# A change to a kernel

A Trainium2 kernel in raw Bass. Each change is traced through the code before it is run; then its result is given, and at the end why.

## The inputs

From the reference program:

~~~python
D_MODEL = 1024
BATCH = 1
SEQ = 512
DEPTH = 1
CHUNK = 64
POOL_WIDTH = D_MODEL // 2
POOL_GROUPS = 4
POOL_GROUP_DIM = POOL_WIDTH // POOL_GROUPS
POOL_WINDOWS = (2, 4, 8, 16)
CONV_WIDTH = D_MODEL // 2
CONV_K = 31
D_FF = 4 * D_MODEL
IN_COLS = POOL_WIDTH + 2 * CONV_WIDTH + 2 * D_MODEL
EPS = 1e-6
NSA_HEADS = 8
NSA_KV_GROUPS = 2
NSA_HPG = NSA_HEADS // NSA_KV_GROUPS
NSA_HEAD_DIM = 64
N_NSA_BRANCH = 3
CMP_LEN = 32
CMP_STRIDE = 16
CMP_HIDDEN = 128
SLC_LEN = 64
SLC_TOPK = 16
WINDOW = 512
Q_BLOCK = 128
FORCE_SCORE = 1.0e4
GLA_HEADS = 4
GLA_DK = 64
GLA_DV = 128
GLA_GATE_RANK = 16
GLA_GATE_TAU = 16.0
GLA_CHUNK = 64
ROPE_THETA = 500000.0
ROPE_DIM = NSA_HEAD_DIM // 4
D_FF_2 = (8 * D_MODEL + 3 * 256 - 1) // (3 * 256) * 256
NEG_INF = -1e30
NSA_Q_COLS = NSA_HEADS * NSA_HEAD_DIM
NSA_KV_COLS = N_NSA_BRANCH * 2 * NSA_KV_GROUPS * NSA_HEAD_DIM
NSA_GATE_COLS = NSA_HEADS * N_NSA_BRANCH
GLA_QK_COLS = GLA_HEADS * GLA_DK
GLA_V_COLS = GLA_HEADS * GLA_DV
def setup_inputs(seed=0):
    out = dict(first_inputs(seed))
    for name, value in second_inputs(seed + 1).items():
        if name != "x":
            out[name + "_2"] = value
    return out
def setup_inputs(seed=0):
    import zlib
    import numpy as np
    out = dict(_drawn_inputs(seed))
    spreads = {}
    factors = {'conv_b': 2.851,
     'conv_ln_b': 5.95,
     'norm_mix_2': 6.48,
     'cmp_pe_k_2': 8.0,
     'cmp_pe_v_2': 38.038,
     'cmp_k_w1_2': 3.97,
     'cmp_k_w2_2': 4.038,
     'gla_gate_b_2': 5.708,
     'gla_norm_2': 8.0,
     'norm_ffn_2': 17.057}
    for name, (base, spread) in spreads.items():
        noise = np.random.default_rng([zlib.crc32(name.encode()), seed]).standard_normal(out[name].shape)
        drawn = base * np.exp(spread * noise) if base else spread * noise
        out[name] = jnp.asarray(drawn.astype(out[name].dtype))
    for name, factor in factors.items():
        out[name] = (out[name] * factor).astype(out[name].dtype)
    return out
~~~

## The kernel

This version passes the check below. Parts that the changes do not touch are left out, as marked.

~~~python
import itertools
import numpy as np
import concourse.bass as bass
from concourse import mybir
from contextlib import ExitStack
P = 128
T = 512
D = 1024
KT = D // P
TT = T // P
POOL_G = 4
CONV_K = 31
# ... lines 13 to 77 left out
def build(nc, a, out):
# ... lines 79 to 81 left out
    def at(name, shape, dt, kb):
        return nc.alloc_sbuf_tensor_at(name, [P] + shape, dt, offset=16512 + int(kb * KB))
# ... lines 84 to 91 left out
    CB = 96
    IDENT = at("ident", [P], f32, CB)
# ... lines 94 to 103 left out
    SB = 105
    SQ = [at(f"sq{i}", [T], f32, SB + 2 * i) for i in range(2)]
    HS = [at(f"h_now{i}", [T], f32, SB + 4 + 2 * i) for i in range(2)]
    SQA, RS, RSTD = (at(n, [T], f32, SB + 8 + 2 * j) for j, n in enumerate(("sq_sum", "root", "rstd")))
    ROOTR, RSTDR = at("root_rows", [P], f32, SB + 10), at("rstd_rows", [P], f32, SB + 10.5)
# ... lines 109 to 126 left out
    SG = [at(f"glu_tanh{i}", [T], f32, SB + 4 + 2 * i) for i in range(2)]
# ... lines 128 to 132 left out
    MRAW = [at(f"mlp_raw{i}", [KT, SLAB], f32, kb) for i, kb in enumerate((64, R1 + 56, 48))]
    MLO = [at(f"mlp_lo{i}", [KT, SLAB], f32r, kb) for i, kb in enumerate((64, R1 + 56, 48))]
    MHI = [at(f"mlp_hi{i}", [KT, SLAB], f32r, kb) for i, kb in enumerate((72, 56))]
    MSUM = [at(f"mlp_sums{i}", [3, 4, P], f32, kb) for i, kb in enumerate((80, R1 + 82))]
    MSUML = [at(f"mlp_sums_lo{i}", [3, 4, P], f32r, kb) for i, kb in enumerate((80, R1 + 82))]
    MSUMH = [[at(f"mlp_sums_hi{i}", [2, 4, P], f32r, kb), at(f"mlp_last_sum_hi{i}", [1, 4, P], f32r, kb2)]
             for i, (kb, kb2) in enumerate(((86, 90), (SB + 8, R1 + 64)))]
# ... lines 140 to 143 left out
    RL = [at(f"relu{i}", [T], f32, SB + 4 + 2 * i) for i in range(2)]
    SMRAW, SMW = at("small_raw", [KT, P], f32, SB + 4), at("small_hi_and_lo", [KT, P], f32r, R1 + 82)
    PAIR32 = at("identity_pair", [32], f32, CB + 3.5)
    UHI, ULO = at("u_hi", [KT, T], f32r, R1), at("u_lo", [KT, T], f32r, R1 + 16)
    FF = [at(f"f_now{i}", [T], f32, SB + 2 * i) for i in range(2)]
    G = [nc.alloc_psum_tensor(f"gemm{i}", [P, T], f32) for i in range(4)]
    M = [nc.alloc_psum_tensor(f"misc{i}", [P, T], f32) for i in range(4)]
    ctx = ExitStack()
    sems = {}
    def S(name):
        if name not in sems:
            sems[name] = ctx.enter_context(nc.semaphore(name))
        return sems[name]
# ... lines 157 to 219 left out
    def lo_of(s):
        return EARLY_LO[EARLY[s]] if s in EARLY else MLO[(s - ML) % 3] if in_mlp(s) else WLO[SLOT[s]]
    def f_hi(t):
        return FHI[:, t % F_RING, :] if t < 5 * F_RING else FHI_END[:, t - 5 * F_RING, :]
    def f_lo(t):
        return FLO[:, t % F_RING, :] if t < 5 * F_RING else FLO_END[:, t - 5 * F_RING, :]
    UP_ORDER = (1, 6, 7, 5, 2, 4, 3)
    UP_JOINS = 9
    UP_U2, UP_U3, UP_U4, UP_C22, UP_C11, UP_C21, UP_RELU0, UP_C12, UP_RELU1 = range(1, 10)
    def up_done(u, p):
        return S("products"), 7 * (u - FIRST7) + UP_ORDER.index(p) + 1
    def up_joined(u, n):
        return S("joined"), UP_JOINS * (u - FIRST7) + n
    def up_copied(u):
        return S("copied"), u - FIRST7 + 1
    def up_bank(u, p):
        return M[(7 * (u - FIRST7) + UP_ORDER.index(p)) % 4]
    def up_read(u, p):
        return up_copied(u) if p == 1 else up_joined(u, {6: UP_U2, 7: UP_U3, 5: UP_C22, 2: UP_C11, 4: UP_C21, 3: UP_C12}[p])
    def up_part(sem, u, n):
        return S(sem), 3 * (u - FIRST7) + n
    def part(t, s):
        return t[:, 0:6, :] if s >= PH["fdown2"][0] else t[:]
    def col(name, j=0, h=False):
        return PV[:, ROW0[name] + j:ROW0[name] + j + 1]
    def tiles(ap):
        return ap.rearrange("(k p) c -> p k c", p=P)
    w_in, w_po, w_co, w_o = (tiles(a[n][0]) for n in ("w_in", "w_pool_out", "w_conv_out", "w_o"))
    w_up, w_down = tiles(a["w_up"][0]), tiles(a["w_down"][0])
    ds = bass.ds
    block = ctx.enter_context(nc.Block())
    CONST_DMAS = 7
    def small_groups(t, c0):
        return [t[:, :, 0:64].rearrange("p k (a x) -> p k a x", x=32)[:, :, :, c0:c0 + 16], t[:, :, 64 + 2 * c0:96 + 2 * c0]]
    ONEB, GTH, GATES = at("one", [1], f32, CB + 8), at("gate_tanh_small", [TT, 24], f32, CB + 8.125), at("gates", [TT, 24], f32, CB + 8.5)
    EL = at("gla_chunk_decay", [2, TT], f32, CB + 8.875)
    W1 = [at(f"cmp_w1_{i}", [16, P], f32, R1 + 8 * i) for i in range(2)]
    A = at("gla_attn", [GLA_H, T], f32, R1 + 16)
    OSB = at("gla_out", [GLA_H, T], f32, R1 + 16)
    RG = at("gla_gate", [GLA_H, T], f32, R1 + 24)
    QG, KG = at("q_gla", [2, T], f32, R1 + 32), at("k_gla", [2, T], f32, R1 + 36)
    VG = at("v_gla", [TT, GLA_H, GLA_DV], f32, R1 + 40)
    CUM, SMALL = at("log_decay", [2, T], f32, R1 + 48), at("lr_and_gates", [T], f32, R1 + 52)
    LEVM = at("level_masks", [LEVELS + 1, P], mybir.dt.uint8, R1 + 54)
    LEV32 = at("level_masks32", [LEVELS + 1, P], f32, R1 + 55)
    QL, KL = at("q_level", [2, T], f32, R1 + 55), at("k_level", [2, T], f32, R1 + 59)
    QLS, KLS = [at("q_level_even", [2, T], f32, R1), QL], [at("k_level_even", [2, T], f32, R1 + 4), KL]
    KG_TURNED = KLS[0][:, :, T // 2:T].rearrange("p j (r n) -> p j r n", n=P)
    RESET = at("chunk_start", [T], f32, R1 + 59)
    RS4 = at("gla_roots", [T], f32, R1 + 56)
    SQH = [SQ[0][:], SQ[1][:], KL[:, 0, :], KL[:, 1, :]]
    ONE32 = at("one_32nd", [P], f32, CB + 6.5)
    ST = at("gla_state", [2, 3, GLA_DV], f32, R1 + 63)
    KTOK = at("k_tokens", [TT, GLA_H * GLA_DK], f32, SB + 4)
    VS = [at(f"v_stage{i}", [T], f32, SB + 10 + 2 * i) for i in range(2)]
    QR, QT = at("q_raw", [4, T], f32, R1 + 66), at("q_rope", [4, T], f32, R1 + 32)
    KR, VT = at("k_rope", [2, T], f32, R1 + 74), at("v_tokens", [2, TT, P], f32, R1 + 78)
    RAWC = at("kv_cmp_raw", [2, T], f32, R1 + 82)
    RK = at("k_swapped", [2, T], f32, SB + 10)
    COS, SIN = at("cos", [T], f32, SB + 8), at("sin", [T], f32, R1 + 86)
    OBHI, OBLO = at("ob_hi", [4, T], f32r, R1 + 40), at("ob_lo", [4, T], f32r, R1 + 48)
    WINDOWS_DONE = (0 + 1 + 2 + 3) + (N_UP - FIRST7) + 3 + 16
    ZP = at("cmp_windows", [2, 16, 2 * 32], f32, R1 + 48)
    PES = at("cmp_positions_swapped", [2, 16], f32, R1 + 58)
    VBD = at("v_cmp_blocks", [2, 4 * HD], f32, R1 + 82)
    W2 = [at(f"cmp_w2_{i}", [HD], f32, CB + 6 + 0.25 * i) for i in range(2)]
    HT, HX = at("cmp_tanh", [P], f32, R1 + 64.5), at("cmp_hidden", [P], f32, R1 + 65)
    HXT, KC = at("cmp_hidden_T", [4, 32], f32, R1 + 65.5), at("k_cmp", [32], f32, R1 + 60)
# ... lines 288 to 293 stand in the diff
    FS = [at(f"o_factor{i}", [2], f32, R1 + 86.5 + 0.0625 * i) for i in range(2)]
    OAHI, OALO = at("oa_hi", [4, T], f32r, R1 + 66), at("oa_lo", [4, T], f32r, R1 + 56)
    AHI, ALO = at("ffn_in_hi", [8, 4, T // 2], f32r, R1), at("ffn_in_lo", [8, 4, T // 2], f32r, R1 + 32)
    ASUM = at("ffn_in_sums", [4, 4, T // 2], f32, R1 + 48)
    FRAW = [at(f"ffn_raw{i}", [KT, SLAB], f32, kb) for i, kb in enumerate((R1 + 64, 48, 64))]
    FLO_ = [at(f"ffn_lo{i}", [KT, SLAB], f32r, kb) for i, kb in enumerate((R1 + 64, 48, 64))]
    FHI_ = [at(f"ffn_hi{i}", [KT, SLAB], f32r, kb) for i, kb in enumerate((56, 72))]
    FSUM = [at(f"ffn_sums{i}", [3, 4, P], f32, kb) for i, kb in enumerate((R1 + 72, 80))]
    FSUML = [at(f"ffn_sums_lo{i}", [3, 4, P], f32r, kb) for i, kb in enumerate((R1 + 72, 80))]
    FSUMH = [at(f"ffn_sums_hi{i}", [3, 4, P], f32r, kb) for i, kb in enumerate((R1 + 78, 88))]
    XGN, FUP = at("x_gained_pair", [2, T], f32, R1 + 72), at("ffn_up", [2, T], f32, R1 + 84)
    FGATE = at("ffn_gate", [2, T], f32, SB + 4)
    JP1, JU2, JU3, JU4 = (at(n, [T // 2], f32, kb) for n, kb in (("copy_p1", 86), ("join_u2", 87), ("join_u3", 94), ("join_u4", 95)))
    ACTH, ACTL = at("ffn_act_hi", [KT, T], f32r, 16), at("ffn_act_lo", [KT, T], f32r, 32)
    OTK = at("out_tokens", [TT, D], f32, R1)
    XG = at("x_gained", [KT, T], f32, R1 + 16)
    ROOT_TOK, RSTD_TOK = at("out_root", [TT], f32, SB + 12), at("out_rstd", [TT], f32, SB + 12.5)
    SQE = at("end_squares", [2, T], f32, R1 + 82)
    END, HALF = PH["fdown_end"][2], T // 2
    GE = [G[(END + q) % 4] for q in range(4)]
    OUT_BANKS = [M[0], M[1], M[2], GE[0], GE[1], M[0], M[1], M[2]]
    OUT_AT = [1, 2, 3, 4, 5, 7, 6, 8]
    MEAN_BANKS = [M[3], GE[2]]
    X_BANKS = G + M[1:4] + [G[2]]
    X_ORDER = (2, 0, 1, 3, 4, 5, 6, 7)
    read = [S(f"misc_read{i}") for i in range(4)]
    STEPS = 8 * TT
    SCORE = [M[0:2], G[2:4]]
    PT_BANK = [(2, 2)] * (STEPS - 2) + [(2, 0)] * 2
    GATE_AHEAD, GATE_FIRST, GATE_LAST = 5, 17, 16
    SHARES = [0] + list(itertools.accumulate(2 if s and s % 8 == 0 else 1 for s in range(STEPS)))
    GATE_DONE = [GATE_FIRST + (8 * 24 - GATE_FIRST - GATE_LAST) * n // SHARES[-1] for n in SHARES]
    BLOCK_STEP = [next((n for n in range(STEPS) if GATE_DONE[n + 1] >= 24 * (bl + 1)), STEPS) for bl in range(8)]
    A_OUT_STEP = [n + 2 if n % 8 == 6 else n + 1 for n in BLOCK_STEP]
    H2, F2 = 7 * KT, 4 * KT
    SIDE = [slice(0, HALF), slice(HALF, T)]
    FFN_ROOT, FFN_RSTD = 5, 3
    SF, N_W = PH["fgate0"][0], 11
    W_SLAB = [PH[f"fgate{w}"][0] - SF for w in range(N_W)]
    SEVENS = [W_SLAB[w] + n for w in range(1, N_W) for n in range(2) if w + n != 2 or n == 0]
    GATE_N, UP_N = [[SEVENS.index(W_SLAB[w] + n) for w in range(2, N_W)] for n in range(2)]
    GATE_N, UP_N = [None, 0] + GATE_N, [None, None] + UP_N
    JOINS_TO = [sum(7 if x in UP_N else 8 for x in range(n)) for n in range(len(SEVENS))]
    SEVEN_OF = {f_: n for n, f_ in enumerate(SEVENS)}
    SPLIT_AT = [SF + sum(3 if x in SEVEN_OF else 1 for x in range(f_)) for f_ in range(N_SLABS - SF + 1)]
    TILE_HI_AT, SUMS_HI_AT = (5, 6, 7, 8, 10, 11, 13, 14), (9, 12, 15, 16)
    UP7 = N_UP - FIRST7
    PRODUCTS_0, JOINED_0, COPIED_0, SUMMED_0, PARTS_0, GAINED_0 = 7 * UP7, UP_JOINS * UP7, UP7, 3 * UP7, 4, KT
    PART_OF = {1: 1, 7: 1, 5: 2, 6: 2, 4: 2, 2: 3, 3: 3}
    LEFT_OF = {1: 0, 2: 2, 4: 3, 5: 4, 6: 5, 7: 6, 3: 7}
    ORDER = (1, 6, 7, 5, 2, 4, 3)
    U2_AT, U3_AT, U4_AT, C22_AT, C11_AT, C21_AT, C12_AT, SCALED_AT = range(1, 9)
    def done_at(n, p):
        return 7 * n + ORDER.index(p) + 1
    def joined_at(n, x):
        return S("joined"), JOINED_0 + JOINS_TO[n] + x
    def p_bank(n, p):
        return M[(done_at(n, p) - 1) % 4]
    def p_read(n, p):
        return (S("copied"), COPIED_0 + n + 1) if p == 1 else joined_at(n, {6: U2_AT, 7: U3_AT, 5: C22_AT, 2: C11_AT, 4: C21_AT, 3: C12_AT}[p])
    def sums_of(n):
        return FSUM[(n + 1) % 2], FSUMH[(n + 1) % 2], FSUML[(n + 1) % 2]
    def slab_done(f_):
        return (S("products"), PRODUCTS_0 + 7 * (SEVEN_OF[f_] + 1)) if f_ in SEVEN_OF else (S("block_full"), BLOCKS_BEFORE[SF + f_ + 1])
    ffn_raw_ready = [S("up_raw_ready1"), raw_ready[0], raw_ready[1]]
    def ffn_raw_full(f_):
        n = f_ % 3
        before = ring_pieces(n - 1, SF - 1) if n else 32 * (1 + len(range(1, N_ML, 3)))
# ... lines 362 to 513 left out
    def _(pe):
        def gemm(s, m, kts, col0, hi, lo, ready=None):
            pe.wait_ge(evac[m % 4], m // 4 + 1)
            bank, first = G[m % 4], True
            for n, kt in enumerate(kts):
                if ready:
                    ready(n)
                for w, x in ((hi_of, hi), (hi_of, lo), (lo_of, hi)):
                    last = n == len(kts) - 1 and w is lo_of
                    mm = nc.tensor.matmul(bank[:], w(s)[:, kt, col0:col0 + P], x(n), start=first, stop=last)
# ... lines 524 to 572 left out
        def mean_rows(src, start, stop, bank=M[0]):
            for j in range(TT):
                mm = nc.tensor.matmul(bank[32 * j:32 * j + 32, 0:P], INV[1024][:, 0:32], src[:, j * P:(j + 1) * P], start=start, stop=stop)
            return mm
        def spread_rstd(bank, n):
            pe.wait_ge(S("rows_inverted"), n)
            for j in range(TT):
                mm = nc.tensor.matmul(bank[:, j * P:(j + 1) * P], SEL[:, j:j + 1].broadcast_to([P, P]), RSTDR[:], start=True, stop=True)
# ... lines 581 to 655 left out
        def end_by_halves(name, hi, lo, q, first, last):
            s, m = PH[name][0] + 3, PH[name][2] + 6 + q % 2
            bank = G[m % 4] if q < 2 else M[q]
            if first == 0 and q < 2:
                pe.wait_ge(evac[m % 4], m // 4 + 1)
            for n in range(first, last):
                w, x = ((hi_of, hi), (hi_of, lo), (lo_of, hi))[n % 3]
                mm = nc.tensor.matmul(bank[:, 0:HALF], w(s)[:, n // 3, P * (q % 2):P * (q % 2) + P], x(n // 3)[:, SIDE[q // 2]],
# ... lines 664 to 674 left out
        def half_spread(half, bank):
            rows = slice(64 * half, 64 * half + 64)
            for j in range(2):
                mm = nc.tensor.matmul(bank[:, j * P:(j + 1) * P], SEL[rows, 2 * half + j:2 * half + j + 1].broadcast_to([64, P]),
# ... lines 679 to 744 left out
        def up_product(u, p):
# ... lines 746 to 752 left out
            for pair in range(4):
                (ah, al), (bh, bl) = left(p, pair), up_right(u, p, pair)
                for n, (w, x) in enumerate(((bh, ah), (bh, al), (bl, ah))):
                    mm = nc.tensor.matmul(up_bank(u, p)[:, 0:HALF], w, x, start=pair == 0 and n == 0, stop=pair == 3 and n == 2)
# ... lines 757 to 812 left out
        misc = [Count(x) for x in read]
        def take(b):
            if misc[b].n or misc[b].extra:
                misc[b].wait(pe)
            misc[b].n += 1
            return M[b]
# ... lines 819 to 862 left out
        b1 = take(1)
# ... lines 864 to 867 left out
        for j in range(2):
            rows = slice(32 * j, 32 * j + 32)
            nc.tensor.matmul(take(2 + j)[:], W2G[rows, j * P:(j + 1) * P], SMALL[rows, :], start=True, stop=True).then_inc(S("decay_in"), 1)
        gemm(s0 + 2, m0 + 4, range(KT), P, h(UHI), h(ULO))
        slab(s0 + 3, h(HHI), h(HLO), ready=h_ready(hlo))
        def to_tokens(src, bank, sem):
            for t in range(TT):
                mm = nc.tensor.transpose(bank[:, t * P:(t + 1) * P], src[:, t * P:(t + 1) * P], IDENT[:])
            mm.then_inc(S(sem), 1)
        def v_head(hd):
            pe.wait_ge(*evac_at(BLOCKS_BEFORE[s0 + 3] + hd))
            to_tokens(VS[hd % 2], take(hd), "v_T")
# ... lines 880 to 886 left out
        def level(l):
# ... lines 888 to 893 left out
            for j in range(2):
                banks = take(2 * j), take(2 * j + 1)
# ... lines 896 to 910 left out
        def v_branch(i):
            pe.wait_ge(*evac_at(BLOCKS_BEFORE[s0 + 7] + 3 + 2 * i))
            to_tokens(VS[i], take(0), "vb_T")
# ... lines 914 to 924 left out
        for j in range(2):
            to_tokens(KL[:, j, :], take(j), "k_T")
# ... lines 927 to 929 left out
        for j in range(2):
            bank = take(2 + j)
            for c in range(3):
                for q in range(2):
                    hd = 2 * j + q
                    mm = nc.tensor.matmul(bank[q * 64:q * 64 + 64, c * P:(c + 1) * P], KTOK[:, c, hd * 64:hd * 64 + 64],
# ... lines 936 to 941 left out
        for j in range(2):
            banks = take(2 * j), take(2 * j + 1)
# ... lines 944 to 956 left out
        for hd in range(GLA_H):
            pe.wait_ge(S("gla_sq_ready"), hd + 1)
            bank = take(0) if hd == 0 else bank
            nc.tensor.matmul(bank[32 * hd:32 * hd + 32, :], INV[128][:, 0:32], SQH[hd], start=True, stop=True).then_inc(S("gla_mean"), 1)
        gate_block(2)
        pe.wait_ge(S("gla_rstd"), 1)
        for hd in range(GLA_H):
            nc.tensor.matmul(take((hd + 1) % 4)[:], ONE32[32 * hd:32 * hd + 32, :], RS4[32 * hd:32 * hd + 32, :],
# ... lines 965 to 970 left out
        bank = take(2)
        for j in range(16):
            for kv in range(2):
                mm = nc.tensor.matmul(bank[64 * kv:64 * kv + 64, 0:P], ZP[:, kv, j, :], W1[kv][:, j, :], start=j == 0, stop=j == 15)
# ... lines 975 to 988 left out
        nc.tensor.transpose(take(3)[:, 0:P], HX[:], IDENT[:]).then_inc(S("hidden_T"), 1)
        gate_part(6, 0, 8)
        misc[3].wait(pe)
        bank = take(0)
        for g in range(2):
            mm = nc.tensor.matmul(bank[64 * g:64 * g + 64, 0:N_CMP], W2[0][:], HXT[:, g, 0:N_CMP], start=True, stop=True)
        mm.then_inc(S("cmp_full"), 1)
        bank = take(1)
        for g in range(2):
            mm = nc.tensor.matmul(bank[0:32, 64 * g:64 * g + 64], HXT[:, 2 + g, :], W2[1][:], start=True, stop=True)
        mm.then_inc(S("cmp_full"), 1)
        gate_part(6, 8, 12)
        misc[0].wait(pe)
        pe.wait_ge(S("masks_ready"), 1)
        banks = take(2), take(3)
        for g in range(2):
            nc.tensor.matmul(banks[g][:].rearrange("p (t h n) -> p t h n", h=4, n=32), IDENTB[:],
                             CMPMB[:].unsqueeze(2).broadcast_to([P, TT, 4, 32]), start=True, stop=False)
        for t in range(TT):
            for q in range(4):
                o = P * t + 32 * q
                for g in range(2):
                    mm = nc.tensor.matmul(banks[g][:, o:o + N_CMP], QR[64 * g:64 * g + 64, q, t * P:(t + 1) * P],
                                          KC[64 * g:64 * g + 64, 0:N_CMP], start=False, stop=t == TT - 1 and q == 3)
                    if t == TT - 1 and q == 3:
                        mm.then_inc(S("cmp_scores"), 1)
        gate_part(6, 12, 24)
        gate_block(7)
        pe.wait_ge(S("cmp_scaled"), 2)
        for t in range(TT):
            bank = take(t // 2) if t % 2 == 0 else bank
            for g in range(2):
                mm = nc.tensor.transpose(bank[:, (2 * (t % 2) + g) * P:(2 * (t % 2) + g + 1) * P],
                                         PC[:].rearrange("p t h n -> p t (h n)")[:, t, P * g:P * (g + 1)], IDENT[:])
            mm.then_inc(S("probs_T_full"), 1)
        sM, _, mM, _ = PH["merge_a"]
        def gate_matmuls(first, last):
            for x in range(first, last):
                bl, kt, n = x // 24, x % 24 // 3, x % 3
                m, s = mM + bl, sM + bl // 2
                if x % 48 == 0:
                    pe.wait_ge(S("lo_done"), s + 1)
                if x % 24 == 0:
                    if bl < 2:
                        for b in range(mM - 4, mM):
                            if b % 4 == bl:
                                pe.wait_ge(*evac_at(b))
                    else:
                        pe.wait_ge(*evac_at(m - 2))
                w, y = ((hi_of, HHI), (hi_of, HLO), (lo_of, HHI))[n]
                mm = nc.tensor.matmul(G[bl % 2][:], w(s)[:, kt, P * (bl % 2):P * (bl % 2) + P], y[:, kt, :],
                                      start=x % 24 == 0, stop=x % 24 == 23)
                if x % 24 == 23:
                    mm.then_inc(S("block_full"), 1)
        def scores(step):
            t, i, q = step // 8, step % 8 // 4, step % 4
            banks, w = SCORE[step % 2], t * P
            if step >= 2:
                pe.wait_ge(S("exp_done"), 2 * step - 2)
            for g in range(2):
                rows = slice(64 * g, 64 * g + 64)
                nc.tensor.matmul(banks[g][:, 0:w + P], QT[rows, q, w:w + P], KR[rows, i, 0:w + P],
                                 start=True, stop=True).then_inc(S("scores_full"), 1)
        def transpose_probs(step, g):
            t, q = step // 8, step % 4
            pe.wait_ge(S("probs_scaled"), 2 * step + g + 1)
            bank = take(PT_BANK[step][g])
# ... lines 1056 to 1061 stand in the diff
            else:
                take(3)
            for q in range(4):
                for g in range(2):
                    nc.tensor.matmul(M[3][HD * g:HD * g + HD, q * P:(q + 1) * P], VBD[:, g, HD * q:HD * q + HD],
                                     PCT[t // 2][:, 2 * (t % 2) + g, :], start=q == 0, stop=False)
        def values(step):
            t, i, q = step // 8, step % 8 // 4, step % 4
            misc[2].wait(pe)
            misc[0].wait(pe)
            for kb in range(t + 1):
                for g in range(2):
                    mm = nc.tensor.matmul(M[3][HD * g:HD * g + HD, q * P:(q + 1) * P], VT[:, i, kb, g * HD:g * HD + HD],
                                          PT[g][:, kb * P:(kb + 1) * P], start=False, stop=step % 8 == 7 and kb == t)
            mm.then_inc(S("pv_done"), 1)
        pe.wait_ge(S("ropes_ready"), 6)
        gate_matmuls(0, GATE_AHEAD)
        misc[0].wait(pe)
        misc[1].wait(pe)
        scores(0)
        for b in range(mM - 4, mM):
            if b % 4 >= 2:
                pe.wait_ge(*evac_at(b))
# ... lines 1085 to 1094 stand in the diff
            values(step)
        gate_matmuls(GATE_DONE[STEPS], 8 * 24)
        pe.wait_ge(S("oa_lo_ready"), TT)
        s0, _, b0, _ = PH["branch2"]
        for j in range(4):
            pe.wait_ge(S("lo_done"), s0 + j + 1)
            for b in range(4):
                if j == 0 and b in (1, 2):
                    pe.wait_ge(*evac_at(mM + 5 + b))
                hi, lo = ((OAHI, OALO), (OBHI, OBLO))[b % 2]
                gemm(s0 + j, b0 + 4 * j + b, range(4 * (b % 2), 4 * (b % 2) + 4), P * (b // 2), h(hi), h(lo))
        run("wout", h(HHI), h(HLO), ready=h_ready(H2 + KT))
        fbase = H2 + 2 * KT
        def right_of(t, tsum, p, pair):
            if p in (5, 6, 4):
                return tsum[:, (5, 6, 4).index(p), pair, :]
            c0 = P * (p in (7, 3))
            return t[:, 2 * pair + (p in (2, 3)), c0:c0 + P]
        def product(n, p):
            f_, (_, sums_hi, sums_lo) = SEVENS[n], sums_of(n)
            pe.wait_ge(S("lo_done"), SPLIT_AT[f_] + PART_OF[p])
            earlier = done_at(n, p) - 5
            if earlier >= 0:
                pe.wait_ge(*p_read(earlier // 7, ORDER[earlier % 7]))
            bank, a_ = p_bank(n, p), LEFT_OF[p]
            for pair in range(4):
                hi = right_of(FHI_[f_ % 2], sums_hi, p, pair)
                lo = right_of(FLO_[f_ % 3], sums_lo, p, pair)
                for i, (w_, x) in enumerate(((hi, AHI), (hi, ALO), (lo, AHI))):
                    mm = nc.tensor.matmul(bank[:, 0:HALF], w_, x[:, a_, pair, :], start=pair == 0 and i == 0,
                                          stop=pair == 3 and i == 2)
            mm.then_inc(S("products"), 1)
        def up_block(w, b, between=lambda k: None):
            f_, m = W_SLAB[w] + 1, PH[f"fup{w}"][2] + b
            if b == 0:
                pe.wait_ge(S("lo_done"), SPLIT_AT[f_] + 1)
            pe.wait_ge(evac[m % 4], m // 4 + 1)
            for k in range(KT):
                between(k)
                a_ = 2 * (k % 2)
                for n, (w_, x) in enumerate(((FHI_[f_ % 2], AHI), (FHI_[f_ % 2], ALO), (FLO_[f_ % 3], AHI))):
                    mm = nc.tensor.matmul(G[m % 4][:].rearrange("p (a n) -> p a n", n=HALF), w_[:, k, P * b:P * b + P],
                                          x[:, a_:a_ + 2, k // 2, :], start=k == 0 and n == 0, stop=k == KT - 1 and n == 2)
            mm.then_inc(S("block_full"), 1)
        def down_block(w, b):
            f_, m, c, j = PH[f"fpart{w}"][0] - SF, PH[f"fpart{w}"][2] + b, w // 2 - 1, w % 2
            if b == 0:
                pe.wait_ge(S("lo_done"), SPLIT_AT[f_] + 1)
            pe.wait_ge(evac[m % 4], m // 4 + 1)
            for k in range(4):
                if j == 0 and b == 0:
                    pe.wait_ge(S("hlo_ready"), fbase + 4 * c + k + 1)
                e = (4 * c + k) % KT
                for n, (w, x) in enumerate(((FHI_[f_ % 2], ACTH), (FHI_[f_ % 2], ACTL), (FLO_[f_ % 3], ACTH))):
                    mm = nc.tensor.matmul(G[m % 4][:], wide(w)[:, k, P * b:P * b + P], x[:, e, :],
                                          start=k == 0 and n == 0, stop=k == 3 and n == 2)
            mm.then_inc(S("block_full"), 1)
        def last_down(j, b, first, last):
            f_, m = PH["fdown2"][0] - SF + j, PH["fdown2"][2] + 2 * j + b
            if first == 0:
                pe.wait_ge(S("lo_done"), SPLIT_AT[f_] + 1)
                pe.wait_ge(evac[m % 4], m // 4 + 1)
            for n in range(first, last):
                k, (w, x) = n // 3, ((FHI_[f_ % 2], ACTH), (FHI_[f_ % 2], ACTL), (FLO_[f_ % 3], ACTH))[n % 3]
                if j == 0 and n % 3 == 0:
                    pe.wait_ge(S("hlo_ready"), fbase + 16 + k + 1)
# ... lines 1161 to 1165 left out
        def first_gate(b, k):
            m = PH["fgate0"][2] + b
            for n, (w_, x) in enumerate(((FHI_[0], AHI), (FHI_[0], ALO), (FLO_[0], AHI))):
                mm = nc.tensor.matmul(G[m % 4][:].rearrange("p (a n) -> p a n", n=HALF), w_[:, k, P * b:P * b + P], tile(x, k),
# ... lines 1170 to 1208 left out
        def end_block(q):
            half, b = q // 2, q % 2
            pe.wait_ge(evac[(END + q) % 4], (END + q) // 4 + 1)
            cols = slice(half * HALF, (half + 1) * HALF)
            for k in range(6):
                for n, (w, x) in enumerate(((FHI_[E_SLAB % 2], ACTH), (FHI_[E_SLAB % 2], ACTL), (FLO_[E_SLAB % 3], ACTH))):
                    mm = nc.tensor.matmul(GE[q][:, 0:HALF], w[:, k, P * b:P * b + P], x[:, k, cols],
# ... lines 1216 to 1223 left out
        def out_cols(t, ks):
            for k in ks:
                mm = nc.tensor.transpose(OUT_BANKS[2 * t + k // 4][:, (k % 4) * P:(k % 4 + 1) * P], XG[:, k, t * P:(t + 1) * P], IDENT[:])
# ... lines 1227 to 1259 left out
    def _(act):
# ... lines 1261 to 1404 left out
        def root_of_rows(n, root=None, bank=M[0]):
# ... lines 1406 to 1408 left out
            nc.scalar.activation(ROOTR[:], bank[:, 0:P], ACT.Sqrt, bias=EPSB[:]).then_inc(S("rows_rooted"), 1)
        def wo_right(b):
            act.wait_ge(S("right_full"), b + 1)
            act.wait_ge(S("sq_added"), KT)
            nc.scalar.activation(SQ[b][:, SIDE[1]], M[2 + b][:, 0:HALF], ACT.Square).then_inc(S("wo_squared"), 1)
            nc.scalar.activation(Y[:, 6 + b, SIDE[1]], M[2 + b][:, 0:HALF], ACT.Copy).then_inc(S("right_read"), 1)
# ... lines 1415 to 1472 left out
        def up_copy(u):
# ... lines 1474 to 1476 left out
            nc.scalar.activation(MP1[:], up_bank(u, 1)[:, 0:HALF], ACT.Copy).then_inc(S("copied"), 1)
# ... lines 1478 to 1590 left out
        A_(GTH[:], M[1][:, 0:TT * 32].rearrange("p (t n) -> p t n", n=32)[:, :, 0:24], ACT.Tanh, scale=0.5).then_inc(read[1], 1)
        split(4)
        for j in range(2):
            act.wait_ge(read[2 + j], 1)
# ... lines 1595 to 1607 left out
        def v_out(hd):
            act.wait_ge(S("v_T"), hd + 1)
            A_(VG[:, :, hd, :], M[hd][:].rearrange("p (c d) -> p c d", d=P), ACT.Copy).then_inc(read[hd], 1)
# ... lines 1611 to 1639 left out
        for k in range(7):
            for i in range(2):
                if k == 4 + 2 * i:
                    act.wait_ge(S("vb_T"), i + 1)
                    A_(VT[:, i, :, :], M[0][:].rearrange("p (c d) -> p c d", d=P), ACT.Copy).then_inc(read[0], 1)
# ... lines 1645 to 1668 left out
        for j in range(2):
            act.wait_ge(S("k_T"), j + 1)
            A_(KTOK[:, :, j * P:(j + 1) * P], M[j][:].rearrange("p (c d) -> p c d", d=P), ACT.Copy).then_inc(read[j], 1)
# ... lines 1672 to 1675 left out
        for hd in range(GLA_H):
            A_(OSB[:, hd, :], M[hd][:], ACT.Copy).then_inc(read[hd], 1)
        for hd in range(GLA_H):
            act.wait_ge(read[hd], (13, 12, 12, 12)[hd])
            A_(SQH[hd], OSB[:, hd, :], ACT.Square).then_inc(S("gla_sq_ready"), 1)
        act.wait_ge(S("gla_mean"), GLA_H)
        A_(RS4[:], M[0][:], ACT.Sqrt, bias=EPSB[:]).then_inc(read[0], 1)
# ... lines 1683 to 1692 left out
        A_(HXT[:].rearrange("p k n -> p (k n)"), M[3][:, 0:P], ACT.Copy).then_inc(read[3], 1)
# ... lines 1694 to 1697 left out
        for g in range(2):
            act.wait_ge(read[2 + g], 15)
            x = PC[:, :, 4 * g:4 * g + 4, :]
            A_(x, x, ACT.Exp).then_inc(S("cmp_probs"), 1)
        for p in range(2):
            act.wait_ge(S("probs_T_full"), 2 * (p + 1))
            A_(PCT[p][:], M[p][:].rearrange("p (c d) -> p c d", d=P), ACT.Copy).then_inc(read[p], 1)
# ... lines 1705 to 1710 left out
        def probs(step):
            t, q = step // 8, step % 4
            w = (t + 1) * P
            for g in range(2):
                act.wait_ge(S("neg_ready"), 2 * step + g + 1)
                if step >= 2:
                    act.wait_ge(S("probs_T_full"), 2 * step + 1 + g)
                A_(PB[q % 2][:, g, 0:w], SCORE[step % 2][g][:, 0:w], ACT.Exp, bias=NG[q % 2][:, g:g + 1],
                   accum_out=SUM[q % 2][:, g:g + 1]).then_inc(S("exp_done"), 1)
        def scale_probs(step):
            t, q = step // 8, step % 4
            act.wait_ge(S("factor_ready"), step + 1)
            for g in range(2):
                x = PB[q % 2][:, g, 0:(t + 1) * P]
                A_(x, x, ACT.Copy, scale=FS[q % 2][:, g:g + 1]).then_inc(S("probs_scaled"), 1)
# ... lines 1726 to 1731 left out
        for step in range(STEPS):
            if step + 1 < STEPS:
# ... lines 1734 to 1736 left out
            if step + 2 < STEPS:
# ... lines 1738 to 1746 left out
        for bl in range(8):
            if A_OUT_STEP[bl] >= STEPS:
# ... lines 1749 to 1792 left out
        for k in range(KT):
# ... lines 1794 to 1801 left out
            A_(AHI[:, 2 * (k % 2):2 * (k % 2) + 2, k // 2, :], XT[:, k, :].rearrange("p (a n) -> p a n", n=HALF), ACT.Copy,
# ... lines 1803 to 1820 left out
        def copy_p1(n):
# ... lines 1822 to 1824 left out
            A_(JP1[:], p_bank(n, 1)[:, 0:HALF], ACT.Copy).then_inc(S("copied"), 1)
# ... lines 1826 to 1878 left out
        def end_square(q):
            act.wait_ge(*evac_at(END + q))
            cols = slice(q // 2 * HALF, (q // 2 + 1) * HALF)
# ... lines 1882 to 1899 left out
    def _(dve):
        V = nc.vector
# ... lines 1902 to 1908 left out
        step = Count(S("vector_step"))
# ... lines 1910 to 1939 left out
        V.tensor_copy(IDENT[:], SETUP[:, 0, :]).then_inc(S("entry_made"), 1)
# ... lines 1941 to 1975 left out
        V.tensor_copy(IDENTB[:], IDENT[:])
        for r in (64, 96):
            V.tensor_copy(PAIR32[r:r + 32, :], IDENT[r:r + 32, r:r + 32])
# ... lines 1979 to 2124 left out
        def scaled_half(half, k, gain="norm_mix_post"):
            bank, sem = ((M[1], "y_left"), (M[2], "y_scaled"))[half]
            y = Y[:, k, SIDE[half]]
            V.scalar_tensor_tensor(y, y, col(gain, k), bank[:, 0:HALF], MUL, MUL).then_inc(S(sem), 1)
# ... lines 2129 to 2198 left out
        def up_join(u, p, dst, added):
            dve.wait_ge(*up_done(u, p))
            V.tensor_tensor(dst, added[:], up_bank(u, p)[:, 0:HALF], ADD).then_inc(S("joined"), 1)
# ... lines 2202 to 2298 left out
        def add_left(k):
            full(b0 + k)
            y = Y[:, k, SIDE[0]]
            V.tensor_tensor(y, y, G[(b0 + k) % 4][:, 0:HALF], ADD).then_inc(evac[(b0 + k) % 4], 1)
        def add_right(b):
            dve.wait_ge(S("right_full"), 3 + b)
            y = Y[:, 6 + b, SIDE[1]]
            V.tensor_tensor(y, y, M[2 + b][:, 0:HALF], ADD).then_inc(S("right_read"), 1)
# ... lines 2307 to 2354 left out
        dve.wait_ge(read[1], 1)
        V.tensor_scalar(GATES[:], GTH[:], 0.5, 0.5, MUL, ADD)
        dve.wait_ge(S("gpsimd_prepared"), 1)
        for j in range(2):
            dve.wait_ge(S("decay_in"), j + 1)
            V.tensor_scalar(QL[:, j, :], M[2 + j][:], col("gla_gate_b_2", j), None, ADD).then_inc(read[2 + j], 1)
# ... lines 2361 to 2392 left out
        def pick(l):
            for hd in range(GLA_H):
                dve.wait_ge(S("level_full"), 4 * l + hd + 1)
                if l < LEVELS:
# ... lines 2397 to 2399 left out
                    V.copy_predicated(late, mask, M[hd][:, 0:T // 2].rearrange("p (r b x) -> p r b x", r=2, x=h)).then_inc(read[hd], 1)
                else:
# ... lines 2402 to 2404 left out
                    ins.then_inc(read[hd], 1)
# ... lines 2406 to 2429 left out
        for j in range(2):
# ... lines 2431 to 2436 left out
            V.scalar_tensor_tensor(ST[:, j, 2, :], ST[:, j, 1, :], EL[:, j, 2:3], u[:, 2 * P:3 * P], MUL, ADD).then_inc(read[2 + j], 1)
# ... lines 2438 to 2445 left out
        dve.wait_ge(read[0], 14)
# ... lines 2447 to 2450 left out
        def gla_normed(hd):
            b = (hd + 1) % 4
            dve.wait_ge(S("late_full"), hd + 1)
            V.scalar_tensor_tensor(OSB[:, hd, :], OSB[:, hd, :], col("gla_norm_2"), M[b][:], MUL, MUL).then_inc(read[b], 1)
            dve.wait_ge(read[b], (15, 13, 13, 13)[b])
            V.tensor_tensor(OSB[:, hd, :], OSB[:, hd, :], RG[:, hd, :], MUL).then_inc(S("ob_ready"), 1)
        rope(0)
        gla_normed(0)
        split(14)
        gla_normed(1)
        rope(1)
        gla_normed(2)
        gla_normed(3)
        rope(2)
        rope(3)
        split(15)
        dve.wait_ge(S("branch_tanh"), GLA_H + 1)
        V.scalar_tensor_tensor(HX[:], HT[:], 1.0, M[2][:, 0:P], ADD, MUL).then_inc(read[2], 1)
        rope(4)
        rope(5)
        dve.wait_ge(S("cmp_full"), 1)
        V.tensor_scalar(KC[:, 0:N_CMP], M[0][:, 0:N_CMP], 0.5, None, MUL).then_inc(read[0], 1)
        dve.wait_ge(S("cmp_full"), 2)
        dve.wait_ge(S("gpsimd_prepared"), 6)
        for g in range(2):
            for q in range(4):
                ins = V.tensor_scalar(VBD[32 * q:32 * q + 32, g, HD * q:HD * q + HD], M[1][0:32, HD * g:HD * g + HD], 0.5, None, MUL)
        ins.then_inc(read[1], 1)
        for hd in range(GLA_H):
            dve.wait_ge(S("ob_hi_ready"), hd + 1)
            V.scalar_tensor_tensor(OBLO[:, hd, :], OSB[:, hd, :], 0.5, f(OBHI[:, hd, :]), MUL, SUB).then_inc(S("ob_lo_ready"), 1)
        for g in range(2):
            x = M[2 + g][:].rearrange("p (t h n) -> p t h n", h=4, n=32)
            mx = MXC[:, 16 * g:16 * g + 16].rearrange("p (t h) -> p t h", h=4)
            dve.wait_ge(S("cmp_scores"), g + 1)
            step.inc(V.reduce_max(mx, x, AX.X))
            step.wait(dve)
            step.inc(V.tensor_scalar(mx, mx, -1e29, None, MAX))
            step.wait(dve)
            V.tensor_tensor(PC[:, :, 4 * g:4 * g + 4, :], x, mx.unsqueeze(3).broadcast_to([P, TT, 4, 32]), SUB).then_inc(read[2 + g], 1)
        for g in range(2):
            sm = SMC[:, 16 * g:16 * g + 16].rearrange("p (t h) -> p t h", h=4)
            dve.wait_ge(S("cmp_probs"), g + 1)
            step.inc(V.reduce_sum(sm, PC[:, :, 4 * g:4 * g + 4, :], AX.X))
            step.wait(dve)
            step.inc(V.tensor_scalar(sm, sm, 1e-30, None, MAX))
            step.wait(dve)
            step.inc(V.reciprocal(sm, sm))
            step.wait(dve)
            step.inc(V.tensor_tensor(FC[:].rearrange("p (t h) -> p t h", h=HEADS)[:, :, 4 * g:4 * g + 4], sm,
                                     GATES[:, :, 12 * g:12 * g + 12:3], MUL))
        for g in range(2):
            x = PC[:, :, 4 * g:4 * g + 4, :]
            step.wait(dve, 1 - g)
            V.tensor_tensor(x, x, FC[:].rearrange("p (t h) -> p t h", h=HEADS)[:, :, 4 * g:4 * g + 4].unsqueeze(3).broadcast_to([P, TT, 4, 32]),
                            MUL).then_inc(S("cmp_scaled"), 1)
        split(16)
        def row_max(s):
            w = (s // 8 + 1) * P
            for g in range(2):
                dve.wait_ge(S("scores_full"), 2 * s + g + 1)
                diagonal = SCORE[s % 2][g][:, w - P:w]
                V.tensor_tensor(diagonal, diagonal, CAUS32[:], ADD).then_inc(S("masked"), 1)
            for g in range(2):
                dve.wait_ge(S("masked"), 2 * s + g + 1)
                V.reduce_max(NG[s % 2][:, g:g + 1], SCORE[s % 2][g][:, 0:w], AX.X, negate=True).then_inc(S("neg_ready"), 1)
        def probs_copy(s, g):
            w = (s // 8 + 1) * P
# ... lines 2519 to 2524 stand in the diff
            step.inc(V.reciprocal(FS[q % 2][:], SUM[q % 2][:]))
            step.wait(dve)
            V.tensor_tensor(FS[q % 2][:], FS[q % 2][:], GATES[:, t, 3 * q + 1 + i:24:12], MUL).then_inc(S("factor_ready"), 1)
        def oa_lo(t):
            dve.wait_ge(S("oa_hi_ready"), t + 1)
            cols = slice(t * P, (t + 1) * P)
            V.tensor_tensor(OALO[:, :, cols], M[3][:].rearrange("p (q n) -> p q n", n=P), f(OAHI[:, :, cols]), SUB).then_inc(S("oa_lo_ready"), 1)
        row_max(0)
# ... lines 2533 to 2544 stand in the diff
        dve.wait_ge(S("lo_done"), PH["branch2"][0] + 1)
        merge("branch2", 4 * KT, 0.5)
        def add_to_x(j, m, i):
            full(m, i, 4)
            x = XT[:, j + 4 * i, :]
            V.tensor_tensor(x, x, G[m % 4][:], ADD).then_inc(evac[m % 4], 1)
        def even_lo(f_):
            dve.wait_ge(S("hi_done"), SPLIT_AT[f_] + 1)
            V.tensor_tensor(upper(FLO_[f_ % 3], 0), upper(FRAW[f_ % 3], 0), f(upper(FHI_[f_ % 2], 0)), SUB).then_inc(S("lo_done"), 1)
        def sums_lo(f_):
            dve.wait_ge(S("hi_done"), SPLIT_AT[f_] + 2)
            sums, sums_h, sums_l = sums_of(SEVEN_OF[f_])
            V.tensor_tensor(sums_l[:], sums[:], f(sums_h[:]), SUB).then_inc(S("lo_done"), 1)
        def odd_lo(f_):
            dve.wait_ge(S("hi_done"), SPLIT_AT[f_] + 3)
            V.tensor_tensor(upper(FLO_[f_ % 3], 1), upper(FRAW[f_ % 3], 1), f(upper(FHI_[f_ % 2], 1)), SUB).then_inc(S("lo_done"), 1)
        def down_lo(f_):
            if f_ < N_SLABS - SF:
                dve.wait_ge(S("hi_done"), SPLIT_AT[f_] + 1)
                V.tensor_tensor(part(FLO_[f_ % 3], SF + f_), part(FRAW[f_ % 3], SF + f_), f(part(FHI_[f_ % 2], SF + f_)), SUB).then_inc(S("lo_done"), 1)
        X11, X12, X21, X22 = (XGN[:, b, SIDE[half]] for half in range(2) for b in range(2))
        def input_sums(pair):
            dve.wait_ge(S("x_gained"), GAINED_0 + 2 * pair + 2)
            s1, s2, s3, s4 = (ASUM[:, n, pair, :] for n in range(4))
            step.inc(V.tensor_tensor(s1, X21, X22, ADD))
            V.tensor_tensor(s3, X11, X21, SUB)
            step.wait(dve)
            step.inc(V.tensor_tensor(s2, s1, X11, SUB))
            step.wait(dve)
            V.tensor_tensor(s4, X12, s2, SUB).then_inc(S("ffn_in_part"), 1)
        def input_sums_lo(pair):
            dve.wait_ge(S("ffn_in_hi"), SUMS_HI_AT[pair])
            V.tensor_tensor(ALO[:, 4:8, pair, :], ASUM[:, :, pair, :], f(AHI[:, 4:8, pair, :]), SUB).then_inc(S("ffn_sums_split"), 1)
        def ffn_in_lo(k):
            dve.wait_ge(S("ffn_in_hi"), TILE_HI_AT[k])
            a_ = slice(2 * (k % 2), 2 * (k % 2) + 2)
            V.scalar_tensor_tensor(ALO[:, a_, k // 2, :], XT[:, k, :].rearrange("p (a n) -> p a n", n=HALF), col("norm_ffn_2", k),
                                   f(AHI[:, a_, k // 2, :]), MUL, SUB).then_inc(S("ffn_in_lo"), 1)
        s0, _, b0, _ = PH["wout"]
        for k in range(KT):
            if k:
                ffn_in_lo(k - 1)
            if k in (0, 2, 4):
                split_lo(s0 + k // 2 + 1)
            if k == 6:
                down_lo(0)
            if k == KT - 1:
                down_lo(1)
            add_to_x(k, b0 + k, 0)
            if k in (3, 5):
                input_sums((k - 3) // 2)
            if k in (4, 6):
                input_sums_lo((k - 4) // 2)
        ffn_in_lo(KT - 1)
        input_sums(2)
        invert_rows(FFN_ROOT)
        fbase = H2 + 2 * KT
        def join(n, p, out_, added):
            dve.wait_ge(S("products"), PRODUCTS_0 + done_at(n, p))
            V.tensor_tensor(out_, added, p_bank(n, p)[:, 0:HALF], ADD).then_inc(S("joined"), 1)
        def joined_into(n):
            return FUP if n in UP_N else FGATE
        def join_u2(n):
            dve.wait_ge(S("copied"), COPIED_0 + n + 1)
            join(n, 6, JU2[:], JP1[:])
        def join_u3(n):
# ... lines 2611 to 2724 left out
        def end_add(q):
            full(END + q)
            k, cols = 6 + q % 2, slice(q // 2 * HALF, (q // 2 + 1) * HALF)
            V.tensor_tensor(XT[:, k, cols], XT[:, k, cols], GE[q][:, 0:HALF], ADD).then_inc(evac[(END + q) % 4], 1)
# ... lines 2729 to 2743 left out
    def _(pool):
# ... lines 2745 to 2928 left out
        for b in range(2):
            pool.wait_ge(S("end_squared"), b + 1)
            pool.wait_ge(S("sq_added"), 4 * KT - 1 + b)
            Q.tensor_tensor(SQA[:, 0:HALF], SQA[:, 0:HALF], SQE[:, b, 0:HALF], ADD).then_inc(S("sq_added"), 1)
# ... lines 2933 to 2954 left out
~~~

## The check

Each version is built for the chip and then run in the instruction-level simulator with its race detector on. The run must end, and the outputs must be finite and agree with the reference within bounds. A version can fail by a data race, a semaphore race, a deadlock, NaN or inf, wrong values, a read of memory that it has not written, or a refusal by the build. The simulator fills memory that was never written with NaN and refuses most reads of bytes that still belong to an earlier tile. The race detector takes semaphore waits and drains, with what follows from them, as order. Queue order serves between TensorE's matmuls and transposes, except in the row-tile case below; on another engine it does not order a compute instruction's write after an earlier compute instruction's read, whatever the distance. It also counts as data races, when nothing orders them, two engines on one PSUM bank and 32-partition quadrant, reads included; two matmuls from different row tiles of one tiling mode into one bank and quadrant; and two Pool instructions in which different Q7 cores both read or both write the same 16 partitions, the cores being counted from each operand's start partition. A wait on an engine's compute instruction covers its earlier compute instructions. Most reads of SBUF or PSUM bytes last written under another tensor's name are refused, padding included.

## Change 1, to the kernel above

~~~diff
--- before.py
+++ after.py
@@ -288,6 +288,7 @@
     PC, PCT = at("p_cmp", [TT, HEADS, 32], f32, SB), [at(f"p_cmp_T{p}", [TT, P], f32, (R1 + 84, SB + 12)[p]) for p in range(2)]
     PB = [at(f"probs{i}", [2, T], f32, SB + 4 * i) for i in range(2)]
     PT = [at(f"probs_T{i}", [T], f32, SB + 8 + 2 * i) for i in range(2)]
+    PT_PAIR = at("probs_T_pair", [2, T], f32, SB + 8)
     MXC, SMC, FC = (at(n, [TT * HEADS], f32, R1 + 86 + 0.125 * j) for j, n in enumerate(("cmp_max", "cmp_sum", "cmp_factor")))
     NG = [at(f"neg_max{i}", [2], f32, R1 + 86.625 + 0.0625 * i) for i in range(2)]
     SUM = [at(f"row_sum{i}", [2], f32, R1 + 86.75 + 0.0625 * i) for i in range(2)]
@@ -1056,6 +1057,14 @@
             for kb in range(t + 1):
                 mm = nc.tensor.transpose(bank[:, kb * P:(kb + 1) * P], PB[q % 2][:, g, kb * P:(kb + 1) * P], IDENT[:])
             mm.then_inc(S("probs_T_full"), 1)
+        def transpose_both(step):
+            t, q = step // 8, step % 4
+            pe.wait_ge(S("probs_scaled"), 2 * step + 2)
+            bank = take(PT_BANK[step][0])
+            for g in range(2):
+                for kb in range(t + 1):
+                    mm = nc.tensor.transpose(bank[:, g * HALF + kb * P:g * HALF + (kb + 1) * P], PB[q % 2][:, g, kb * P:(kb + 1) * P], IDENT[:])
+                mm.then_inc(S("probs_T_full"), 1)
         def cmp_values(t):
             if t:
                 pe.wait_ge(S("oa_lo_ready"), t)
@@ -1085,10 +1094,14 @@
         scores(1)
         gate_matmuls(GATE_AHEAD, GATE_DONE[0])
         for step in range(STEPS):
-            transpose_probs(step, 0)
-            if step + 2 < STEPS:
+            if step < 16:
                 scores(step + 2)
-            transpose_probs(step, 1)
+                transpose_both(step)
+            else:
+                transpose_probs(step, 0)
+                if step + 2 < STEPS:
+                    scores(step + 2)
+                transpose_probs(step, 1)
             gate_matmuls(GATE_DONE[step], GATE_DONE[step + 1])
             if step % 8 == 0:
                 cmp_values(step // 8)
@@ -2519,6 +2532,11 @@
             dve.wait_ge(S("probs_T_full"), 4 + 2 * s + g + 1)
             b = PT_BANK[s][g]
             V.tensor_copy(PT[g][:, 0:w], M[b][:, 0:w]).then_inc(read[b], 1)
+        def probs_copy_both(s):
+            w = (s // 8 + 1) * P
+            dve.wait_ge(S("probs_T_full"), 4 + 2 * s + 2)
+            b = PT_BANK[s][0]
+            V.tensor_copy(PT_PAIR[:, :, 0:w], M[b][:].rearrange("p (g n) -> p g n", n=HALF)[:, :, 0:w]).then_inc(read[b], 1)
         def factor(s):
             t, i, q = s // 8, s % 8 // 4, s % 4
             dve.wait_ge(S("exp_done"), 2 * s + 2)
@@ -2533,12 +2551,16 @@
         row_max(1)
         factor(0)
         for s in range(STEPS):
-            probs_copy(s, 0)
+            if s < 16:
+                probs_copy_both(s)
+            else:
+                probs_copy(s, 0)
             if s + 1 < STEPS:
                 factor(s + 1)
             if s and s % 8 == 0:
                 oa_lo(s // 8 - 1)
-            probs_copy(s, 1)
+            if s >= 16:
+                probs_copy(s, 1)
             if s + 2 < STEPS:
                 row_max(s + 2)
         oa_lo(TT - 1)
~~~

### Trace

1. The diff, hunk by hunk.
 - Hunk 1 adds `PT_PAIR = at("probs_T_pair", [2, T], f32, SB + 8)`, 4 KiB of SBUF per partition.
 - Hunk 2 adds `transpose_both(step)` on TensorE. It takes one PSUM bank, `M[2]`, puts both groups in it at columns `g * HALF`, and increments `probs_T_full` twice.
 - Hunk 3 has steps 0 to 15 issue `scores(step + 2)` and then `transpose_both(step)`. Steps 16 to 31 keep the old order.
 - Hunk 4 adds `probs_copy_both(s)` on VectorE, one copy from `M[2]` into `PT_PAIR` with one increment of `read[2]`.
 - Hunk 5 has VectorE steps 0 to 15 call it in place of the first `probs_copy` and skip the second.

2. Bytes of the new name. `PT` is `at(f"probs_T{i}", [T], f32, SB + 8 + 2 * i)` for i = 0, 1. With SB = 105, `probs_T0` is KiB 113 to 115 and `probs_T1` is KiB 115 to 117, both above the common base. `PT_PAIR` is KiB 113 to 117, so `PT_PAIR[:, 0, :]` has the bytes of `PT[0]` and `PT_PAIR[:, 1, :]` those of `PT[1]`. `PCT[1]` starts at SB + 12 = 117 and `PB[1]` ends at SB + 8 = 113, so no neighbour is touched. The space was already in use, so no limit moves.

3. Shapes and banks of the transposes. For steps 0 to 7, t = 0 and kb = 0: the outputs are columns 0:128 and 256:384. For steps 8 to 15, t = 1 and kb = 0, 1: columns 0:256 and 256:512. The last column is 512, the end of one 2 KiB bank. Step 16 would have t = 2 and need 384 columns per group, but the `step < 16` test keeps it out. On accumulation, the two groups use disjoint columns and no transpose adds to another, so sharing the bank leaves every value intact.

4. Can the new order deadlock? Trip 0: TensorE has issued `scores(0)` and `scores(1)`. `scores(2)` waits for `exp_done` >= 2*2-2 = 2, the two exponentials of step 0. Those need `neg_ready` 1 and 2, from `row_max(0)`, which VectorE issues before its loop. Next, `transpose_both(0)` waits for `probs_scaled` >= 2, hence `factor_ready` 1, from `factor(0)`, also before the loop. VectorE then waits in `probs_copy_both(0)` for `probs_T_full` >= 6: 4 from the compressed probabilities plus 2 here.
 Middle trip 8: `scores(10)` waits for `exp_done` 18. These are step 8's exponentials, whose `probs_T_full` waits are 17 and 18; the total after step 6 is 4 + 14 = 18. `row_max(8)` was issued in VectorE trip 6. Trip 15: `scores(17)` waits for `exp_done` 32, given by step 15. The printed waits form no cycle. Part of the ScalarE loop is left out.

5. Does `scores(step + 2)` ahead of the transposes overwrite something live? It writes `SCORE[step % 2]`, which is `M[0:2]` or `G[2:4]`, while the transposes write `M[2]` and read `PB`. The `exp_done` wait covers both exponentials that read the old scores, and these in turn waited for `neg_ready`, after the masking and maximum of VectorE. The values in `PB[q % 2]` are replaced only by `probs(step + 2)`, which waits for `probs_T_full` >= 2*(step+2)+1+g = 4+2*step+g+1, exactly the transposes of this step and group. The move is ordered.

6. Semaphore counts on `M[2]`. `take(2)` now happens once per step and `probs_copy_both` increments `read[2]` once, so TensorE's `Count` stays level with the increments through trip 15. From step 16 to 29 there are two takes and two increments per step; `PT_BANK` sends group 1 of steps 30 and 31 to bank 0. Any later wait on `read[2]` with a constant would now be 16 too high; whether one exists lies in lines left out, so nothing is concluded from it.

7. Is the one copy ordered against writers and readers of its bytes? It reads both halves of `M[2]` after `probs_T_full` 6+2s, the second group's increment. The Trainium skill's TensorE page says matmuls complete in program order, so that wait also covers `values(s - 1)`, issued earlier, which read the previous contents at those SBUF bytes. The next `take(2)` waits for the increment of `read[2]`. There is no race on the bank or on the SBUF bytes.

8. Legality of the copy. The source is `[P, 2, w]` in fp32 PSUM and the destination `[P, 2, w]` in fp32 SBUF with a row step of 512 elements. VectorE reads one PSUM tensor. Dim 0 alone gives the partitions, as the skill's SBUF page requires.

9. Who reads the copied data, and under what name? `values(step)` is printed in full and the diff leaves it alone. It waits `misc[2].wait(pe)` and `misc[0].wait(pe)`, then issues a matmul with moving operand `PT[g][:, kb * P:(kb + 1) * P]`. For step 0: g = 0 reads `probs_T0` columns 0:128, g = 1 reads `probs_T1` columns 0:128. Who wrote them? In trip 0 VectorE wrote only `PT_PAIR[:, :, 0:128]`, named `probs_T_pair`. The only printed writer of the `probs_T0`/`probs_T1` names, `probs_copy`, is first called at s = 16.

10. Could an earlier write under the `PT` names save the read? No: the last writer of those bytes is what counts, and the wait on `read[2]` in `values(0)` makes the copy into `PT_PAIR` that last write. The numbers are the right ones in the right place, but the check refuses most reads of bytes last written under another tensor's name, this matmul's among them. The same holds for each of steps 0 to 15, whatever the schedule. From step 16 names agree again.

11. Weighing. Banks, columns, waits and the reordering hold on the printed lines. The naming fault is certain on every schedule and is met at `values(0)`, long before any constant count after the attention loop could matter. The forecast is a refused read of `probs_T0` bytes that still belong to `probs_T_pair`.

Verdict before the run: it reads memory that it has not written, or goes out of bounds (chance of passing: 3 in 100).

### Result

The version read memory that it had not written, or went out of bounds.

~~~text
RuntimeError: Attempt to read data for sbuf tensor probs_T0_201 (id: 157) accessed memory that's potentially conflicting with
  - probs_T_pair_203 (line 83, 
~~~

## Trying a fix

Steps 9 and 10 found it: the message, cut after "line 83,", refuses the read of `probs_T0_201` over `probs_T_pair_203`, which is `values` reading `PT[0]`. For steps below 16 `values` must read `PT_PAIR`; later steps keep `PT`. No other printed line reads either name.

~~~diff
--- before.py
+++ after.py
@@ -1082,5 +1082,6 @@
                 for g in range(2):
                     mm = nc.tensor.matmul(M[3][HD * g:HD * g + HD, q * P:(q + 1) * P], VT[:, i, kb, g * HD:g * HD + HD],
-                                          PT[g][:, kb * P:(kb + 1) * P], start=False, stop=step % 8 == 7 and kb == t)
+                                          (PT_PAIR[:, g, kb * P:(kb + 1) * P] if step < 16 else PT[g][:, kb * P:(kb + 1) * P]),
+                                          start=False, stop=step % 8 == 7 and kb == t)
             mm.then_inc(S("pv_done"), 1)
         pe.wait_ge(S("ropes_ready"), 6)
~~~

Writer and reader now share one name in each step: `probs_T_pair` through step 15, then `probs_T0` and `probs_T1`, whose columns are written afresh before they are read. Bytes, columns and waits stay the same. The remaining risk is a constant wait on `read[2]` in left-out lines, 16 too high after the change, which would deadlock; the `Count` objects printed here stay level, so a pass is the likelier end. Chance of passing: 80 in 100.

The patched version passed the check.

The pass confirms that the two names were the only fault the check had left to report, and that the new order and the `read[2]` counts hold in it; the patched version was not run on a chip. The patch only quiets the check: the program reads the same addresses after the same waits. It gives up no part of the change. Making `PT[0]` and `PT[1]` views of `PT_PAIR` should mend it at the allocation.

## Why change 1 failed

The deciding rule is in the check's own statement: most reads of bytes last written under another tensor's name are refused, this matmul's among them, even where the order and the data are right. Before the change `probs_copy` wrote through `PT[g]` and `values` read through `PT[g]`, so writer and reader shared one tensor. By the code only the checker objects: a chip would read the right fp32 values from those addresses (not run).

The trace in hindsight. The forecast was right, and steps 9 and 10 decided it by setting the writer's name beside the reader's. One phrase is too wide. Step 9 says "in trip 0 VectorE wrote only `PT_PAIR[:, :, 0:128]`"; that trip also runs `factor(1)`, which writes `FS[1]`, and `row_max(2)`, which writes the score diagonals and `NG[0]`. The statement holds for the `PT` bytes alone. Steps 4 and 6 rested partly on left-out lines: the ScalarE loop, and any later constant wait on `read[2]`, which now gets 16 fewer increments. The patched version keeps the new order and counts, so its pass settles both doubts for the check.

To carry over. When a change writes existing bytes through a newly allocated overlapping name, look up every unchanged reader of those bytes and check that it uses that name or a view of the same tensor, or that its bytes are written afresh under its own name before it reads them, even where addresses and waits agree.
